# A change to a kernel

A Trainium2 kernel in Tile for eight cores. Each change is traced through the code before it is run; then its result is given, and at the end why.

## The inputs

From the reference program:

~~~python
D_MODEL = 1024
BATCH = 1
SEQ = 512
DEPTH = 1
HG_HEADS = 8
HG_DK = 128
HG_DV = D_MODEL // HG_HEADS
HG_KW = HG_HEADS * HG_DK
HG_VW = HG_HEADS * HG_DV
CHUNK = 64
CV_WIDTH = D_MODEL
CV_GROUPS = 8
CONV_K = 3
PROJ_WIDTHS = (HG_KW, HG_KW, HG_VW, HG_VW, CV_WIDTH, CV_WIDTH, CV_WIDTH, D_MODEL, D_MODEL)
PROJ_W = sum(PROJ_WIDTHS)
SPLIT_IDX = tuple(int(v) for v in np.cumsum(PROJ_WIDTHS)[:-1])
N_KEYS = 128
N_EXPERTS = N_KEYS * N_KEYS
PK_HEADS = 8
PK_DKEY = 256
PK_HALF = PK_DKEY // 2
PK_TOPK = 16
PEER_BLOCK = 128
PLE_DIM = 256
LN_EPS = 1e-5
RMS_EPS = 1e-6
ALPHA = (2.0 * DEPTH) ** 0.25
BETA = (8.0 * DEPTH) ** -0.25
kernel_name = "hybrid_hgrn2_shortconv_peer_deepnorm"
_drawn_inputs = setup_float32
def setup_float32(seed: int = 0) -> dict:
    key = jax.random.key(0)
    ks = jax.random.split(key, 20)
    f32 = jnp.float32
    nrm = lambda k, shape, s: jax.random.normal(k, shape, f32) * s
    return {
        "x": nrm(ks[0], (BATCH, SEQ, D_MODEL), 1.0),
        "p": nrm(ks[1], (DEPTH, BATCH, SEQ, PLE_DIM), 1.0),
        "w_in": nrm(ks[2], (DEPTH, D_MODEL, PROJ_W), D_MODEL ** -0.5),
        "lb_param": nrm(ks[3], (DEPTH + 1, HG_KW), 0.5),
        "hg_norm_g": 1.0 + nrm(ks[4], (DEPTH, HG_VW), 0.02),
        "conv_w": nrm(ks[5], (DEPTH, CONV_K, CV_WIDTH), CONV_K ** -0.5),
        "conv_b": nrm(ks[6], (DEPTH, CV_WIDTH), 0.02),
        "w_branch_a": nrm(ks[7], (DEPTH, HG_VW, D_MODEL), BETA * HG_VW ** -0.5),
        "w_branch_b": nrm(ks[8], (DEPTH, CV_WIDTH, D_MODEL), BETA * CV_WIDTH ** -0.5),
        "w_out": nrm(ks[9], (DEPTH, D_MODEL, D_MODEL), BETA * D_MODEL ** -0.5),
        "ln1_g": 1.0 + nrm(ks[10], (DEPTH, D_MODEL), 0.02),
        "ln1_b": nrm(ks[11], (DEPTH, D_MODEL), 0.02),
        "pk_w_q": nrm(ks[12], (DEPTH, D_MODEL, PK_HEADS * PK_DKEY), D_MODEL ** -0.5),
        "pk_sub_keys": nrm(ks[13], (DEPTH, PK_HEADS, 2, N_KEYS, PK_HALF), PK_HALF ** -0.5),
        "pk_u": nrm(ks[14], (DEPTH, N_EXPERTS, D_MODEL), D_MODEL ** -0.5),
        "pk_v": nrm(ks[15], (DEPTH, N_EXPERTS, D_MODEL), BETA),
        "ln2_g": 1.0 + nrm(ks[16], (DEPTH, D_MODEL), 0.02),
        "ln2_b": nrm(ks[17], (DEPTH, D_MODEL), 0.02),
        "ple_w_gate": nrm(ks[18], (DEPTH, D_MODEL, D_MODEL), D_MODEL ** -0.5),
        "ple_w_proj": nrm(ks[19], (DEPTH, PLE_DIM, D_MODEL), PLE_DIM ** -0.5),
    }
def setup_float32(seed=0):
    import zlib
    import numpy as np
    out = dict(_drawn_inputs(seed))
    spreads = {}
    factors = {'hg_norm_g': 5.348, 'conv_b': 4.018, 'ln2_g': 3.176, 'ln2_b': 3.194}
    for name, (base, spread) in spreads.items():
        noise = np.random.default_rng([zlib.crc32(name.encode()), seed]).standard_normal(out[name].shape)
        drawn = base * np.exp(spread * noise) if base else spread * noise
        out[name] = __import__('jax').numpy.asarray(drawn.astype(out[name].dtype))
    for name, factor in factors.items():
        out[name] = (out[name] * factor).astype(out[name].dtype)
    return out
def setup_inputs():
    return {k: jnp.asarray(v).astype(jnp.bfloat16) for k, v in setup_float32(0).items()}
~~~

## The kernel

This version passes the check below. Parts that the changes do not touch are left out, as marked.

~~~python
import numpy as np
import concourse.bass as bass
from concourse import mybir
from concourse.kernels.custom_comms import mesh
BF = mybir.dt.bfloat16
F32 = mybir.dt.float32
I32 = mybir.dt.int32
F16 = mybir.dt.float16
A = mybir.AluOpType
AF = mybir.ActivationFunctionType
AX = mybir.AxisListType.X
ET = mybir.EngineType
ALPHA = 2.0 ** 0.25
LN_EPS = 1e-5
RMS_EPS = 1e-6
ALL = ("core_a", "core_b", "hbm")
GROUPS = [list(range(8))]
SYNC = mybir.DependencyInfo(mybir.DependencyClass.Sync, mybir.DependencyReason.DATA)
def input_shard_spec():
    return {
        "p": (None, None, ALL, None),
        "lb_param": (None, ALL),
# ... lines 23 to 32 left out
def kernel(tc, ins, outs):
    with tc.manual_schedule(engines={ET.PE, ET.DVE, ET.Activation, ET.Pool, ET.SP}):
        _body(tc, ins, outs)
def _body(tc, ins, outs):
    nc = tc.nc
    V, S, G, T, SY = nc.vector, nc.scalar, nc.gpsimd, nc.tensor, nc.sync
    out = outs[0]
    with (
        tc.tile_pool(name="sb", bufs=1) as sb,
        tc.tile_pool(name="db", bufs=2) as db,
        tc.tile_pool(name="dr", bufs=1, space=bass.MemoryType.DRAM) as dr,
        tc.tile_pool(name="pp", bufs=1, space=bass.MemoryType.PSUM) as pp,
    ):
        def ps(tag, shape=(128, 512), dt=F32):
            return pp.tile(list(shape), dt, name=f"ps{tag}", tag=f"p{tag}")
        def gate(dma, inst):
            tc.add_manual_dep(dma.ins, inst.ins.name, SYNC, reason="hold a bulk load back")
        def f5(name, dt=F32, w=512, keep=False):
            if keep:
                return sb.tile([128, w], dt, name=name)
            return sb.tile([128, w], dt, name=name, tag="f" if dt == F32 else "b", bufs=8 if dt == F32 else 3)
        xs = sb.tile([128, 4, 1024], BF, name="xs", tag="xs")
        xr = ins["x"][0].rearrange("(m p) d -> p m d", p=128)
        vec = sb.tile([8, 128], BF, name="vec")
        vec1 = sb.tile([32, 128], BF, name="vec1")
        wrm = sb.tile([128, 512], BF, name="wrm")
        V.memset(wrm[:], 0.0)
        def warm(n, tag):
            pw = ps(tag)
            for _ in range(n):
                T.matmul(pw[:], lhsT=wrm[:, 0:128], rhs=wrm[:], start=True, stop=True)
        warm(9, 7)
        for lo, hi in ((0, 256), (256, 768), (768, 1024)):
            SY.dma_start(out=xs[:, :, lo:hi], in_=xr[:, :, lo:hi])
        S.dma_start(out=vec[0:2, :], in_=ins["lb_param"][:, :])
        S.dma_start(out=vec[2:3, :], in_=ins["hg_norm_g"][:, :])
        S.dma_start(out=vec[3:6, :], in_=ins["conv_w"][0])
        S.dma_start(out=vec[6:7, :], in_=ins["conv_b"][:, :])
        pid = SY.partition_id()
        wi = sb.tile([128, 8, 1152], BF, name="wi", tag="wi")
        wir = ins["w_in"][0].rearrange("(k p) c -> p k c", p=128)
        GQ, GF, GV, GO, GCB, GCC, GCH, GGA, GGB = range(9)
# ... lines 75 to 77 left out
        w8 = sb.tile([128, 4, 8, 128], BF, name="w8", tag="w8")
        wa, wb = w8[:, 0], w8[:, 1]
        SY.dma_start(out=wb, in_=ins["w_branch_b"][0].rearrange("(k p) c -> p k c", p=128))
        SY.dma_start(out=wa, in_=ins["w_branch_a"][0].rearrange("(k p) c -> p k c", p=128))
        u = sb.tile([128, 16, 1024], BF, name="u", tag="uv")
        ur = ins["pk_u"][0].rearrange("(a p) d -> p a d", p=128)
        def load_u(a):
            return SY.dma_start(out=u[:, a * 2:(a + 1) * 2, :], in_=ur[:, a * 2:(a + 1) * 2, :])
        wo = sb.tile([128, 8, 1024], BF, name="wo", tag="wo")
        wor = ins["w_out"][0].rearrange("(k p) c -> p k c", p=128)
        def load_wo(a):
            return SY.dma_start(out=wo[:, a * 2:(a + 1) * 2, :], in_=wor[:, a * 2:(a + 1) * 2, :])
# ... lines 90 to 94 left out
        ident = sb.tile([128, 128], BF, name="ident")
        G.memset(ident[:], 1.0)
        G.affine_select(ident[:], ident[:], [[1, 128]], A.is_equal, 0.0, base=0, channel_multiplier=-1)
        ident = ident[:]
        identf = sb.tile([128, 128], F32, name="identf")
        V.memset(identf[:], 1.0 / 1024)
        G.affine_select(identf[:], identf[:], [[1, 128]], A.is_equal, 0.0, base=0, channel_multiplier=-1)
        ones128 = sb.tile([128, 128], BF, name="ones128")
        V.memset(ones128[:], 1.0 / 128)
        scanm = sb.tile([128, 8, 64], BF, name="scanm")
        V.memset(scanm[:], 1.0)
        V.memset(scanm[:, :, 0:1], 0.0)
        mask01 = sb.tile([128, 128], BF, name="mask01")
        V.memset(mask01[:], 1.0)
        eps_r = sb.tile([128, 1], F32, name="eps_r")
        V.memset(eps_r[:], RMS_EPS)
        eps_l = sb.tile([128, 1], F32, name="eps_l")
        V.memset(eps_l[:], LN_EPS)
        onef = sb.tile([128, 1], F32, name="onef")
        V.memset(onef[:], 1.0)
        cu = sb.tile([128, 514], F32, name="cu", tag="cu")
# ... lines 116 to 119 left out
        ident16 = sb.tile([128, 128], F16, name="ident16")
        G.tensor_copy(ident16[:], ident)
        pairm = sb.tile([128, 2, 64], F32, name="pairm")
# ... lines 123 to 125 left out
        sel = sb.tile([128, 8, 16], BF, name="sel")
# ... lines 127 to 130 left out
        onesk = sb.tile([128, 128], F32, name="onesk")
        G.memset(onesk[:], 1.0 / 1024)
        xT = sb.tile([128, 8, 512], BF, name="xT", tag="xT")
# ... lines 134 to 143 left out
        cv = sb.tile([128, 8], F32, name="cv")
        V.tensor_copy(cv[:, 0:2], pv[:, 0:2])
        V.tensor_scalar(cv[:, 2:7], pv[:, 2:7], 0.5, None, op0=A.mult)
        c12 = sb.tile([128, 2], F32, name="c12")
        V.tensor_tensor(c12[:, 0:1], cv[:, 0:1], cv[:, 1:2], op=A.subtract)
        S.activation(c12[:, 1:2], c12[:, 0:1], AF.Tanh, scale=0.5)
        c1 = sb.tile([128, 1], F32, name="c1")
        c2 = sb.tile([128, 1], F32, name="c2")
        c2n = sb.tile([128, 1], F32, name="c2n")
# ... lines 153 to 156 left out
        def zmm(z, g, ks):
            for k in ks:
                i = T.matmul(z[:], lhsT=wi[:, k, g * 128:(g + 1) * 128], rhs=xT[:, k, :], start=(k == 0), stop=(k == 7))
            return i
# ... lines 161 to 193 left out
        vv = sb.tile([128, 4, 128], F16, name="vv", tag="s_vv")
# ... lines 195 to 197 left out
        cc = f5("cc")
# ... lines 199 to 204 left out
        ket = sb.tile([128, 4, 128], F16, name="ket", tag="s_ket")
# ... lines 206 to 215 left out
        st = sb.tile([128, 2, 128], F32, name="st")
        sbf = sb.tile([128, 7, 128], F16, name="sbf")
        at = sb.tile([128, 4, 128], F16, name="at", tag="s_at")
# ... lines 219 to 232 left out
        yall = sb.tile([128, 8, 512], BF, name="yall", tag="yall")
        oall = sb.tile([128, 8, 512], F16, name="oall", tag="xs")
        mT = sb.tile([128, 8, 64], BF, name="mT")
# ... lines 236 to 247 left out
        cc3.remote_dma_broadcast_einops(yall[:], yc[:], remote_sem=cc3.sems[0], repeat="R P F -> S P R F")
        cc3.wait_inc(cc3.sems[0], 16, acquire=[yall[:]])
        sq = f5("sq", BF)
        S.activation(sq[:], po_[:], AF.Square)
        def sigm(z, name, keep=False, cut=1):
            t_ = f5(name, keep=keep)
            w = 512 // cut
# ... lines 255 to 283 left out
        cc3.remote_dma_broadcast_einops(oall[:], of[:], remote_sem=cc3.sems[1], repeat="R P F -> S P R F")
        cc3.wait_inc(cc3.sems[1], 16, acquire=[oall[:]])
        S.preload_act_table_set("exp_and_others")
        sga = f5("sga", keep=True)
# ... lines 288 to 295 left out
        xo = sb.tile([128, 512], BF, name="xo", tag="s_at")
# ... lines 297 to 299 left out
        uT = sb.tile([128, 8, 2048], BF, name="uT", tag="uT")
        ucount = [0]
        banks = [6, 7]
        def fill(n, eng=None):
            for _ in range(n):
                a = ucount[0]
# ... lines 306 to 318 left out
        cv1 = sb.tile([128, 32], F32, name="cv1")
        V.tensor_copy(cv1[:], pvb[:])
        gT, bT, gT2, bT2 = (cv1[:, i * 8:(i + 1) * 8] for i in range(4))
# ... lines 322 to 336 left out
        cc3.remote_dma_broadcast_einops(mT[:], mg[:].rearrange("p (s t) -> p s t", s=8), remote_sem=cc3.sems[2], rearrange="R P S F -> S P R F")
        cc3.wait_inc(cc3.sems[2], 16, acquire=[mT[:]])
        cm3.__exit__(None, None, None)
        gate(load_u(1), i_mg)
        load_u(2)
        wq = sb.tile([128, 8, 256], BF, name="wq")
        SY.dma_start(out=wq[:], in_=ins["pk_w_q"][0].rearrange("(k p) c -> p k c", p=128))
        sk = sb.tile([128, 2, 128], BF, name="sk")
        SY.dma_start(out=sk[:], in_=ins["pk_sub_keys"][0, 0].rearrange("s k d -> k s d"))
# ... lines 346 to 354 left out
        stt = sb.tile([128, 2, 2], F32, name="stt")
        halves = [slice(0, 256), slice(256, 512)]
        for j, js in enumerate(halves):
            V.scalar_tensor_tensor(y[:, js], xo[:, js], ALPHA, pm[:, js], op0=A.mult, op1=A.add, accum_out=stt[:, j, 0:1])
        for j, js in enumerate(halves):
            S.activation(ysq[:, js], y[:, js], AF.Square, accum_out=stt[:, j, 1:2])
        fill(1, "V")
        warm(2, 7)
# ... lines 363 to 365 left out
        mv = sb.tile([128, 4], F32, name="mv")
        V.tensor_copy(mv[:, 0:2], pst[:])
        V.scalar_tensor_tensor(mv[:, 2:3], mv[:, 0:1], mv[:, 0:1], mv[:, 1:2], op0=A.mult, op1=A.subtract)
        S.activation(mv[:, 3:4], mv[:, 2:3], AF.Ln, scale=-1.0, bias=eps_l[:])
        S.activation(mv[:, 3:4], mv[:, 3:4], AF.Exp, scale=-0.5)
        yn = f5("yn", F16)
        for js in halves:
            V.tensor_scalar(yn[:, js], y[:, js], mv[:, 0:1], mv[:, 3:4], op0=A.subtract, op1=A.mult)
        fill(1, "S")
        warm(3, 6)
        x1o = sb.tile([128, 2, 4, 64], F16, name="x1o")
        x1T = sb.tile([128, 2, 8, 4, 64], F16, name="x1T", tag="xT")
        pxs = [ps(3, (128, 4, 64), F16), ps(4, (128, 4, 64), F16)]
        for k in range(4):
            for h in range(2):
                hs = slice(h * 64, (h + 1) * 64)
                T.transpose(pxs[h][:, k, :], yn[hs, k * 128:(k + 1) * 128], ident16[hs, hs])
        for k in range(4):
            V.tensor_scalar(x1o[:, 0, k, :], pxs[0][:, k, :], gT[:, k:k + 1], bT[:, k:k + 1], op0=A.mult, op1=A.add)
        for k in range(4):
            i_x1 = S.activation(x1o[:, 1, k, :], pxs[1][:, k, :], AF.Identity, scale=gT[:, 4 + k:5 + k], bias=bT[:, 4 + k:5 + k])
        cmx = tc.collective(replica_groups=GROUPS, shared_outs=[x1T[:, 0], x1T[:, 1]], sems=2, stream="x")
        ccx = cmx.__enter__()
        for h in range(2):
            ccx.remote_dma_broadcast_einops(x1T[:, h].rearrange("p r k t -> p r (k t)"), x1o[:, h].rearrange("p k t -> p (k t)"),
                                            remote_sem=ccx.sems[h], repeat="R P F -> S P R F")
            ccx.wait_inc(ccx.sems[h], 16, acquire=[x1T[:, h]])
        cmx.__exit__(None, None, None)
        S.preload_act_table_set("gelu_and_others")
        gate(load_u(4), i_x1)
        for a in range(5, 8):
            load_u(a)
        wp = w8[:, 2:4].rearrange("p k b c -> p k (b c)")
        SY.dma_start(out=wp, in_=ins["ple_w_proj"][0].rearrange("(k p) c -> p k c", p=128))
        po = sb.tile([64, 256], BF, name="po")
        SY.dma_start(out=po[:], in_=ins["p"][0, 0])
        def prep():
            ppo = ps(0, (128, 2, 64), BF)
            for k in range(2):
                T.transpose(ppo[:, k, :], po[:, k * 128:(k + 1) * 128], ident[0:64, 0:64])
            poT = sb.tile([128, 2, 80], BF, name="poT")
            G.memset(poT[:, :, 64:80], 0.0)
            V.tensor_copy(poT[:, :, 0:64], ppo[:])
            H(1)
            pproj = sb.tile([128, 3, 256], F32, name="pproj")
            for js in ((0, 1), (2,)):
                ppj = ps(js[0] // 2, (128, 2, 256))
                for i, j in enumerate(js):
                    lo = (0, 32, 48)[j]
                    for k in range(2):
                        for n in range(4):
                            T.matmul(ppj[n * 32:(n + 1) * 32, i, :], lhsT=poT[:, k, lo:lo + 32],
                                     rhs=wp[:, k, n * 256:(n + 1) * 256], start=(k == 0), stop=(k == 1), tile_position=(0, n * 32))
                S.activation(pproj[:, js[0]:js[0] + len(js), :], ppj[:, 0:len(js), :], AF.Copy, scale=0.5)
            H(1)
            return pproj
        iorev = sb.tile([128, 2, 128], I32, name="iorev")
        G.iota(iorev[:], [[0, 2], [-1, 128]], base=127, channel_multiplier=0)
        NC = 70
        posrev = sb.tile([128, NC], I32, name="posrev")
# ... lines 426 to 428 left out
        io16 = sb.tile([128, 16], BF, name="io16")
        G.iota(io16[:], [[-1, 16]], base=15, channel_multiplier=0, allow_small_or_imprecise_dtypes=True)
        iotab = sb.tile([128, 128, 16], BF, name="iotab")
        G.iota(iotab[:], [[-1, 128], [0, 16]], base=127, channel_multiplier=0, allow_small_or_imprecise_dtypes=True)
        psk = ps(3, (128, 2, 128), BF)
        for s_ in range(2):
            T.transpose(psk[:, s_, :], sk[:, s_, :], ident)
        skT = sb.tile([128, 2, 128], BF, name="skT")
        V.tensor_copy(skT[:], psk[:])
# ... lines 438 to 442 left out
        qhT = sb.tile([128, 2, 4, 8, 16], F16, name="qhT", tag="cu")
# ... lines 444 to 448 left out
        for s_ in range(2):
            S.activation(qhT[:, s_].rearrange("p q r t -> p r q t"), pqh[s_][:].rearrange("p (r q t) -> p r q t", r=8, q=4), AF.Copy)
        v = sb.tile([128, 16, 1024], BF, name="v", tag="uv")
        vr = ins["pk_v"][0].rearrange("(a p) d -> p a d", p=128)
        hT = sb.tile([128, 16, 512], BF, name="hT", tag="wo")
        hs_ = {"n": 0}
        def H(n=2):
            for _ in range(n):
                a, half = divmod(hs_["n"], 2)
                if a >= 16:
                    return
                hs_["n"] += 1
                if half == 0:
                    if ucount[0] <= a:
                        fill(a + 1 - ucount[0], "S")
                    hs_["ph"] = ps(2 + a % 2)
                ph = hs_["ph"]
                for k in range(half * 4, half * 4 + 4):
                    i_ = T.matmul(ph[:], lhsT=uT[:, k, a * 128:(a + 1) * 128], rhs=x1T[:, k // 4, :, k % 4, :], start=(k == 0), stop=(k == 7))
                if half == 1:
                    S.activation(hT[:, a, :], ph[:], AF.Gelu)
                    if a % 2 == 1:
                        b = a // 2
                        gate(SY.dma_start(out=v[:, b * 2:(b + 1) * 2, :], in_=vr[:, b * 2:(b + 1) * 2, :]), i_)
# ... lines 473 to 482 left out
        def topk(q):
            i = q % 2
            sp = db.tile([128, 2, 128], I32, name="sp")
# ... lines 486 to 488 left out
            tp = db.tile([128, 2, 16], F32, name="tp")
            sr = db.tile([128, 2, 128], F32, name="sr")
# ... lines 491 to 499 left out
            cd = db.tile([128, NC], F32, name="cd")
# ... lines 501 to 505 left out
            iv = db.tile([128, 2, 16], I32, name="iv")
            V.tensor_scalar(iv[:], tp[:].bitcast(I32), 127, None, op0=A.bitwise_and)
            yield
            cp = db.tile([128, NC], I32, name="cp")
# ... lines 510 to 512 left out
            t16 = db.tile([128, 16], F32, name="t16")
            cr = db.tile([128, NC], F32, name="cr")
# ... lines 515 to 520 left out
            nb_ = db.tile([128, 2], F32, name="nb_")
            V.tensor_scalar(nb_[:, 0:1], t16[:, 0:1], -0.5, None, op0=A.mult)
            tw = db.tile([128, 16], F32, name="tw")
            S.activation(tw[:], t16[:], AF.Tanh, scale=0.5, bias=nb_[:, 0:1])
            yield
            ab = db.tile([128, 2, 16], I32, name="ab")
# ... lines 527 to 530 left out
            ivb = db.tile([128, 2, 16], BF, name="ivb")
            V.tensor_copy(ivb[:], iv[:])
            yield
            eq = db.tile([128, 2, 16, 16], BF, name="eq")
# ... lines 535 to 539 left out
            isel = db.tile([128, 2, 16], F32, name="isel")
            V.reduce_sum(isel[:], eq[:], axis=AX)
            yield
            den = db.tile([128, 16], F32, name="den")
            V.tensor_scalar(den[:], tw[:], -1.0, 1.0, op0=A.mult, op1=A.add)
            yield
            pk = db.tile([128, 16, 3], BF, name="pk")
# ... lines 547 to 555 left out
            pr = db.tile([16, 8, 48], BF, name="pr", bufs=4)
# ... lines 557 to 573 left out
        scr = sb.tile([128, 4, 128, 16], BF, name="scr", tag="wi")
        grs = [sb.tile([128, 2, 8, 16, 16], BF, name=f"grs{i}", tag=t_) for i, t_ in enumerate(("xs", "yall"))]
        ens = [None] * 4
        gr = [None] * 4
        def entr(qq):
            pen = ps(4 + qq, (128, 2, 3, 16), BF)
            for i in range(2):
                pv_ = prs[qq * 2 + i][:].rearrange("t r (k w) -> t w (r k)", w=3)
                for w_ in range(3):
                    T.transpose(pen[:, i, w_, :], pv_[:, w_, :], ident[0:16, 0:16])
            en = db.tile([128, 2, 3, 16], BF, name="en")
            V.tensor_copy(en[:], pen[:])
            ens[qq * 2], ens[qq * 2 + 1] = en[:, 0], en[:, 1]
        def onehot(q, part=None):
            if part is None:
                for i in range(3):
# ... lines 590 to 599 left out
        def gmat(q, t4):
            ea, ebt, gs = scr[:, 0], scr[:, 1], scr[:, 2 + q % 2]
            pg = ps((6, 7, 0, 1)[t4], (128, 4, 128))
            for t in range(4):
                T.matmul(pg[:, t, :], lhsT=ebt[:, :, t4 * 4 + t], rhs=ea[:, :, t4 * 4 + t], start=True, stop=True)
            S.activation(gs[:, :, t4 * 4:t4 * 4 + 4].rearrange("p i t -> p t i"), pg[:], AF.Copy)
        def gsend(q):
            g_ = grs[q // 2][:, q % 2]
            mesh.tile_mesh_alltoall_device(tc, g_.rearrange("p r i t -> p r (i t)"), scr[:, 2 + q % 2].rearrange("p (c i) t -> p c (i t)", c=8),
                                           replica_groups=GROUPS, stream=f"g{q}")
            gr[q] = g_
        hv = hT[:].rearrange("p a (r q t) -> p a r q t", r=8, q=4)
        pqs = sb.tile([128, 2, 16, 8, 16], BF, name="pqs", tag="w8")
        def pmul(q, lo, hi):
            V.tensor_tensor(pqs[:, q % 2, lo:hi], hv[:, lo:hi, :, q, :], gr[q][:, :, lo:hi, :].rearrange("p r i t -> p i r t"), op=A.mult)
        def h2():
            H(2)
        def fh():
            H(1)
            fill(2, "S")
            H(1)
        pproj = None
        inter((topk(0), topk(1)), 13, [fh] * 5)
        fill(16, "S")
        inter((topk(2), topk(3)), 13, [h2, h2, lambda: entr(0), h2, h2])
        pproj = prep()
        onehot(0)
        H(4)
# ... lines 628 to 642 left out
        late = sb.tile([128, 16384], BF, name="late", tag="uT")
        wg = late[:, 0:8192].rearrange("p (k c) -> p k c", k=8)
        wgr = ins["ple_w_gate"][0].rearrange("(k p) c -> p k c", p=128)
        x2Ts = [sb.tile([128, 8, 32], BF, name=f"x2T{i}") for i in range(3)]
        for t_ in x2Ts[1:]:
            G.memset(t_[:, :, 16:32], 0.0)
        S.preload_act_table_set("natural_log_exp_and_others")
        lst = {}
        gbr = sb.tile([128, 2, 8, 32], BF, name="gbr")
        G.tensor_copy(gbr[:], cv1[:, 16:32].rearrange("p (s k) -> p s k", s=2).unsqueeze(3).broadcast_to([128, 2, 8, 32]))
        catr = sb.tile([128, 2, 4, 32], F32, name="catr")
        G.memset(catr[:], 0.0)
        def pv_mm(q, lo, hi):
            for i in range(lo, hi):
                h, a = divmod(i, 16)
                if a == 0:
                    lst["py"] = ps((4 if q % 2 == 0 else 2) + h)
                i_ = T.matmul(lst["py"][:], lhsT=pqs[:, q % 2, a].rearrange("p r t -> p (r t)"), rhs=v[:, a, h * 512:(h + 1) * 512],
                              start=(a == 0), stop=(a == 15))
                if a == 15:
                    reduce_(q, h)
            return i_
        rys = [late[:, 14336 + i * 1024:15360 + i * 1024].rearrange("p (h f) -> p h f", h=2) for i in range(2)]
        def reduce_(q, h):
            yv = late[:, 12288 + (q % 2) * 1024 + h * 512:12288 + (q % 2) * 1024 + (h + 1) * 512]
            S.activation(yv, lst["py"][:], AF.Copy)
            mesh.tile_mesh_alltoall_device(tc, rys[q % 2][:, h, :], yv, "R (S t) f -> S (R t) f", {"S": 8, "t": 16},
                                           replica_groups=GROUPS, stream=f"r{q}{h}")
        def ysum(q, h):
            if h == 0:
                lst["sy"] = ps(0, (128, 8, 16))
            for b in range(4):
                T.matmul(lst["sy"][:, h * 4 + b, :], lhsT=rys[q % 2][:, h, b * 128:(b + 1) * 128], rhs=sel, start=True, stop=True)
        def bt(ap, w):
            return ap.unsqueeze(w).broadcast_to([128, 8, 16])
        def ln2(q):
            z = db.tile([128, 8, 16], F32, name="z")
            lst["z"] = z
            sq2 = db.tile([128, 8, 16], F32, name="sq2")
            cat = db.tile([128, 2, 16], F32, name="cat")
            V.scalar_tensor_tensor(z[:], x1o[:].rearrange("p h k t -> p (h k) t")[:, :, q * 16:(q + 1) * 16], ALPHA, lst["sy"][:],
                                   op0=A.mult, op1=A.add)
            S.activation(sq2[:], z[:], AF.Square)
            V.reduce_sum(cat[:, 0, :], z[:].rearrange("p b t -> p t b"), axis=AX)
            V.reduce_sum(cat[:, 1, :], sq2[:].rearrange("p b t -> p t b"), axis=AX)
            lst["cat"] = cat
        def ln2b(q):
            z = lst["z"]
            pst2 = ps(1, (128, 2, 16))
            T.matmul(pst2[:], lhsT=onesk[:], rhs=lst["cat"][:], start=True, stop=True)
            m2 = db.tile([128, 3, 16], F32, name="m2")
            V.tensor_copy(m2[:, 0:2, :], pst2[:])
            V.tensor_tensor(m2[:, 2, :], m2[:, 0, :], m2[:, 0, :], op=A.mult)
            V.tensor_tensor(m2[:, 1, :], m2[:, 1, :], m2[:, 2, :], op=A.subtract)
            S.activation(m2[:, 1, :], m2[:, 1, :], AF.Ln, bias=eps_l[:])
            S.activation(m2[:, 1, :], m2[:, 1, :], AF.Exp, scale=-0.5)
            V.tensor_tensor(z[:], z[:], bt(m2[:, 0, :], 1), op=A.subtract)
            V.tensor_tensor(z[:], z[:], bt(gT2, 2), op=A.mult)
            V.tensor_tensor(z[:], z[:], bt(m2[:, 1, :], 1), op=A.mult)
            xt, lo = ((x2Ts[0], 0), (x2Ts[0], 16), (x2Ts[1], 0))[q]
            V.tensor_tensor(xt[:, :, lo:lo + 16], z[:], bt(bT2, 2), op=A.add)
        def gate_mm(j, half):
            xt = x2Ts[j]
            if half == 0:
                lst["px2"], lst["pgt"] = ps(7, (128, 256)), ps(6, (128, 256))
            px2, pgt = lst["px2"], lst["pgt"]
            for k in range(half * 4, half * 4 + 4):
                for n in range(4):
                    T.matmul(pgt[n * 32:(n + 1) * 32, :], lhsT=xt[:, k, :], rhs=wg[:, k, n * 256:(n + 1) * 256],
                             start=(k == 0), stop=(k == 7), tile_position=(0, n * 32))
            for n in range(4):
                T.matmul(px2[n * 32:(n + 1) * 32, half * 128:(half + 1) * 128], lhsT=xt[:, n * 2 + half, :], rhs=ident,
                         start=True, stop=True, tile_position=(0, n * 32))
        def outg(j):
            gate_mm(j, 0)
            gate_mm(j, 1)
            sgt = db.tile([128, 256], F32, name="sgt")
            V.tensor_scalar(sgt[:], lst["pgt"][:], -40.0, None, op0=A.max)
            S.activation(sgt[:], sgt[:], AF.Exp, scale=-1.0)
            S.activation(sgt[:], sgt[:], AF.Ln, bias=onef[:])
            S.activation(sgt[:], sgt[:], AF.Exp, scale=-1.0)
            lst["sgt"] = sgt
        def outf(j, part):
            sgt = lst["sgt"]
            if part == 0:
                V.scalar_tensor_tensor(sgt[:], sgt[:], 2.0, pproj[:, j, :], op0=A.mult, op1=A.mult)
                lst["fo"] = db.tile([128, 256], BF, name="fo")
            else:
                V.tensor_tensor(lst["fo"][:], sgt[:], lst["px2"][:], op=A.add)
        def send(j):
            fo = lst["fo"]
            lo, rows = ((0, 32), (32, 16), (48, 16))[j]
            fall = late[:, 8192 + (j % 2) * 2048:10240 + (j % 2) * 2048].rearrange("p (r c) -> p r c", r=8)
            mesh.tile_mesh_allgather_device(tc, fall, fo[:], "R P F -> S P R F", replica_groups=GROUPS, stream=f"f{j}")
            ov = out[0].rearrange("(r x) c -> x r c", r=8)[lo:lo + rows]
            for n in range(4):
                (SY if n % 2 == 0 or j < 2 else S).dma_start(out=ov[:, :, n * 256:(n + 1) * 256], in_=fall[n * 32:n * 32 + rows, :, :])
        def ld_wg(k, i_):
            gate(SY.dma_start(out=wg[:, k * 2:k * 2 + 2, :], in_=wgr[:, k * 2:k * 2 + 2, :]), i_)
        ld_wg(0, pv_mm(0, 0, 12))
        for t4 in range(4):
# ... lines 744 to 750 left out
        for q in range(1, 4):
            pmul(q + 1, 0, 16) if q < 3 else None
            pv_mm(q, 0, 4)
            if q == 1:
# ... lines 755 to 759 left out
            ysum(q - 1, 1)
            ln2(q - 1)
            pv_mm(q, 12, 20)
            ln2b(q - 1)
            pv_mm(q, 20, 28)
            if q == 2:
                outg(0)
                outf(0, 0)
                outf(0, 1)
            pv_mm(q, 28, 32)
            if q == 2:
                send(0)
        outg(1)
        gw, bw, gg, bg = (ps(t_, (128, 2, 256))[:, 0] for t_ in (2, 3, 4, 5))
        for half in range(2):
            for k in range(half * 4, half * 4 + 4):
                for n in range(4):
                    T.matmul(gw[n * 32:(n + 1) * 32, :], lhsT=gbr[:, 0, k, :], rhs=wg[:, k, n * 256:(n + 1) * 256],
                             start=(k == 0), stop=(k == 7), tile_position=(0, n * 32))
        ysum(3, 0)
        ysum(3, 1)
        z = db.tile([128, 8, 16], F32, name="z")
        sq2 = db.tile([128, 8, 16], F32, name="sq2")
        cat = db.tile([128, 2, 16], F32, name="cat")
        V.scalar_tensor_tensor(z[:], x1o[:].rearrange("p h k t -> p (h k) t")[:, :, 48:64], ALPHA, lst["sy"][:], op0=A.mult, op1=A.add)
        S.activation(sq2[:], z[:], AF.Square)
        V.tensor_tensor(x2Ts[2][:, :, 0:16], z[:], bt(gT2, 2), op=A.mult)
        V.reduce_sum(cat[:, 0, :], z[:].rearrange("p b t -> p t b"), axis=AX)
        V.reduce_sum(cat[:, 1, :], sq2[:].rearrange("p b t -> p t b"), axis=AX)
        V.tensor_copy(catr[:, :, :, 0:16], cat[:].unsqueeze(2).broadcast_to([128, 2, 4, 16]))
        outf(1, 0)
        outf(1, 1)
        send(1)
        for k in range(8):
            for n in range(4):
                T.matmul(bw[n * 32:(n + 1) * 32, :], lhsT=gbr[:, 1, k, :], rhs=wg[:, k, n * 256:(n + 1) * 256],
                         start=(k == 0), stop=(k == 7), tile_position=(0, n * 32))
        gate_mm(2, 0)
        pst3 = ps(1, (128, 2))
        for i in range(2):
            T.matmul(pst3[:, i:i + 1], lhsT=catr[:, i].rearrange("p n t -> p (n t)"), rhs=onesk[:, 0:1], start=True, stop=True)
        gate_mm(2, 1)
        for i, o_ in enumerate((gg, bg)):
            for k in range(2):
                for n in range(4):
                    T.matmul(o_[n * 32:(n + 1) * 32, k * 128:(k + 1) * 128], lhsT=gbr[:, i, n * 2 + k, :], rhs=ident,
                             start=True, stop=True, tile_position=(0, n * 32))
        m3 = db.tile([128, 4], F32, name="m3")
        V.tensor_copy(m3[:, 0:2], pst3[:])
        V.scalar_tensor_tensor(m3[:, 2:3], m3[:, 0:1], m3[:, 0:1], m3[:, 1:2], op0=A.mult, op1=A.subtract)
        S.activation(m3[:, 3:4], m3[:, 2:3], AF.Ln, scale=-1.0, bias=eps_l[:])
        S.activation(m3[:, 3:4], m3[:, 3:4], AF.Exp, scale=-0.5)
        S.preload_act_table_set("exp_and_others")
        V.tensor_scalar(m3[:, 0:1], m3[:, 0:1], -1.0, None, op0=A.mult)
        gws = f5("gws", w=256)
        V.tensor_scalar(gws[:], gw, m3[:, 0:1], None, op0=A.mult)
        t1 = f5("t1", w=256)
        V.tensor_tensor(t1[:], gws[:], lst["pgt"][:], op=A.add)
        V.scalar_tensor_tensor(t1[:], t1[:], m3[:, 3:4], bw, op0=A.mult, op1=A.add)
        t3 = f5("t3", w=256)
        S.activation(t1[:], t1[:], AF.Tanh, scale=0.5)
        V.tensor_scalar(gws[:], gg, m3[:, 0:1], None, op0=A.mult)
        V.tensor_tensor(t3[:], gws[:], lst["px2"][:], op=A.add)
        V.scalar_tensor_tensor(t3[:], t3[:], m3[:, 3:4], bg, op0=A.mult, op1=A.add)
        V.scalar_tensor_tensor(t1[:], t1[:], 1.0, pproj[:, 2, :], op0=A.add, op1=A.mult)
        fo = db.tile([128, 256], BF, name="fo")
        V.tensor_tensor(fo[:], t1[:], t3[:], op=A.add)
        lst["fo"] = fo
        send(2)
~~~

## The check

Each version is built for the chip and then run in the instruction-level simulator with its race detector on. The run must end, and the outputs must be finite and agree with the reference within bounds. A version can fail by a data race, a semaphore race, a deadlock, NaN or inf, wrong values, a read of memory that it has not written, or a refusal by the build. The simulator fills memory that was never written with NaN and refuses most reads of bytes that still belong to an earlier tile. Tile gives a tile its slot at its first write; tiles of one tag take their slots in the order in which the code first writes them, while other ready work may be reordered; a deadlock over slots is found when the kernel is built.

## Change 1, to the kernel above

~~~diff
--- before.py
+++ after.py
@@ -403,20 +403,17 @@
             ppo = ps(0, (128, 2, 64), BF)
             for k in range(2):
                 T.transpose(ppo[:, k, :], po[:, k * 128:(k + 1) * 128], ident[0:64, 0:64])
-            poT = sb.tile([128, 2, 80], BF, name="poT")
-            G.memset(poT[:, :, 64:80], 0.0)
-            V.tensor_copy(poT[:, :, 0:64], ppo[:])
+            poT = sb.tile([128, 2, 64], BF, name="poT")
+            V.tensor_copy(poT[:], ppo[:])
             H(1)
-            pproj = sb.tile([128, 3, 256], F32, name="pproj")
-            for js in ((0, 1), (2,)):
-                ppj = ps(js[0] // 2, (128, 2, 256))
-                for i, j in enumerate(js):
-                    lo = (0, 32, 48)[j]
-                    for k in range(2):
-                        for n in range(4):
-                            T.matmul(ppj[n * 32:(n + 1) * 32, i, :], lhsT=poT[:, k, lo:lo + 32],
-                                     rhs=wp[:, k, n * 256:(n + 1) * 256], start=(k == 0), stop=(k == 1), tile_position=(0, n * 32))
-                S.activation(pproj[:, js[0]:js[0] + len(js), :], ppj[:, 0:len(js), :], AF.Copy, scale=0.5)
+            pproj = sb.tile([128, 2, 256], F32, name="pproj")
+            ppj = ps(0, (128, 2, 256))
+            for j in range(2):
+                for k in range(2):
+                    for n in range(4):
+                        T.matmul(ppj[n * 32:(n + 1) * 32, j, :], lhsT=poT[:, k, j * 32:(j + 1) * 32],
+                                 rhs=wp[:, k, n * 256:(n + 1) * 256], start=(k == 0), stop=(k == 1), tile_position=(0, n * 32))
+            S.activation(pproj[:], ppj[:], AF.Copy, scale=0.5)
             H(1)
             return pproj
         iorev = sb.tile([128, 2, 128], I32, name="iorev")
@@ -643,15 +640,25 @@
         late = sb.tile([128, 16384], BF, name="late", tag="uT")
         wg = late[:, 0:8192].rearrange("p (k c) -> p k c", k=8)
         wgr = ins["ple_w_gate"][0].rearrange("(k p) c -> p k c", p=128)
-        x2Ts = [sb.tile([128, 8, 32], BF, name=f"x2T{i}") for i in range(3)]
-        for t_ in x2Ts[1:]:
-            G.memset(t_[:, :, 16:32], 0.0)
-        S.preload_act_table_set("natural_log_exp_and_others")
+        x2Ts = [sb.tile([128, 8, 32], BF, name=f"x2T{i}") for i in range(2)]
+        S.preload_act_table_set("exp_and_others")
         lst = {}
-        gbr = sb.tile([128, 2, 8, 32], BF, name="gbr")
-        G.tensor_copy(gbr[:], cv1[:, 16:32].rearrange("p (s k) -> p s k", s=2).unsqueeze(3).broadcast_to([128, 2, 8, 32]))
-        catr = sb.tile([128, 2, 4, 32], F32, name="catr")
-        G.memset(catr[:], 0.0)
+        gbr = sb.tile([128, 8, 2, 16], BF, name="gbr")
+        G.tensor_copy(gbr[:], cv1[:, 16:32].rearrange("p (s k) -> p k s", s=2).unsqueeze(3).broadcast_to([128, 8, 2, 16]))
+        msk = sb.tile([128, 32], F32, name="msk")
+        G.tensor_tensor(msk[:], ident[:, 0:32], ident[:, 32:64], op=A.add)
+        G.tensor_tensor(msk[:], msk[:], ident[:, 64:96], op=A.add)
+        G.tensor_tensor(msk[:], msk[:], ident[:, 96:128], op=A.add)
+        mab = sb.tile([128, 2], F32, name="mab")
+        V.reduce_sum(mab[:], msk[:].rearrange("p (s t) -> p s t", s=2), axis=AX)
+        V.tensor_scalar(mab[:, 0:1], mab[:, 0:1], -1.0 / 16, None, op0=A.mult)
+        mbb = sb.tile([128, 32], BF, name="mbb")
+        V.tensor_scalar(mbb[:], mab[:, 1:2].broadcast_to([128, 32]), 1.0 / 16, None, op0=A.mult)
+        cat3 = sb.tile([128, 2, 32], F32, name="cat3")
+        mhalf = sb.tile([128, 16], F32, name="mhalf")
+        G.memset(mhalf[:], -0.5)
+        eps8 = sb.tile([128, 1], F32, name="eps8")
+        G.memset(eps8[:], 8 * LN_EPS)
         def pv_mm(q, lo, hi):
             for i in range(lo, hi):
                 h, a = divmod(i, 16)
@@ -662,12 +669,23 @@
                 if a == 15:
                     reduce_(q, h)
             return i_
+        falls = [late[:, 8192 + j * 2048:10240 + j * 2048].rearrange("p (r c) -> p r c", r=8) for j in range(2)]
         rys = [late[:, 14336 + i * 1024:15360 + i * 1024].rearrange("p (h f) -> p h f", h=2) for i in range(2)]
         def reduce_(q, h):
             yv = late[:, 12288 + (q % 2) * 1024 + h * 512:12288 + (q % 2) * 1024 + (h + 1) * 512]
             S.activation(yv, lst["py"][:], AF.Copy)
-            mesh.tile_mesh_alltoall_device(tc, rys[q % 2][:, h, :], yv, "R (S t) f -> S (R t) f", {"S": 8, "t": 16},
-                                           replica_groups=GROUPS, stream=f"r{q}{h}")
+            if q < 3:
+                mesh.tile_mesh_alltoall_device(tc, rys[q % 2][:, h, :], yv, "R (S t) f -> S (R t) f", {"S": 8, "t": 16},
+                                               replica_groups=GROUPS, stream=f"r{q}{h}")
+                return
+            if h == 0:
+                lst["cm"] = tc.collective(replica_groups=GROUPS, shared_outs=[rys[1][:, 0, :], rys[1][:, 1, :], falls[0], falls[1][0:64], falls[1][64:128]],
+                                          sems=5, stream="tail")
+                lst["cc"] = lst["cm"].__enter__()
+            cc_ = lst["cc"]
+            cc_.remote_dma_broadcast_einops(rys[1][:, h, :], yv, remote_sem=cc_.sems[h], rearrange="R (S t) f -> S (R t) f",
+                                            sizes={"S": 8, "t": 16})
+            cc_.wait_inc(cc_.sems[h], 16, acquire=[rys[1][:, h, :]])
         def ysum(q, h):
             if h == 0:
                 lst["sy"] = ps(0, (128, 8, 16))
@@ -679,10 +697,13 @@
             z = db.tile([128, 8, 16], F32, name="z")
             lst["z"] = z
             sq2 = db.tile([128, 8, 16], F32, name="sq2")
-            cat = db.tile([128, 2, 16], F32, name="cat")
+            lo = (q - 2) * 16
+            cat = db.tile([128, 2, 16], F32, name="cat") if q < 2 else cat3[:, :, lo:lo + 16]
             V.scalar_tensor_tensor(z[:], x1o[:].rearrange("p h k t -> p (h k) t")[:, :, q * 16:(q + 1) * 16], ALPHA, lst["sy"][:],
                                    op0=A.mult, op1=A.add)
             S.activation(sq2[:], z[:], AF.Square)
+            if q >= 2:
+                V.tensor_tensor(x2Ts[1][:, :, lo:lo + 16], z[:], bt(gT2, 2), op=A.mult)
             V.reduce_sum(cat[:, 0, :], z[:].rearrange("p b t -> p t b"), axis=AX)
             V.reduce_sum(cat[:, 1, :], sq2[:].rearrange("p b t -> p t b"), axis=AX)
             lst["cat"] = cat
@@ -693,50 +714,26 @@
             m2 = db.tile([128, 3, 16], F32, name="m2")
             V.tensor_copy(m2[:, 0:2, :], pst2[:])
             V.tensor_tensor(m2[:, 2, :], m2[:, 0, :], m2[:, 0, :], op=A.mult)
-            V.tensor_tensor(m2[:, 1, :], m2[:, 1, :], m2[:, 2, :], op=A.subtract)
-            S.activation(m2[:, 1, :], m2[:, 1, :], AF.Ln, bias=eps_l[:])
-            S.activation(m2[:, 1, :], m2[:, 1, :], AF.Exp, scale=-0.5)
+            V.scalar_tensor_tensor(m2[:, 1, :], m2[:, 1, :], LN_EPS, m2[:, 2, :], op0=A.add, op1=A.subtract)
+            G.tensor_tensor(m2[:, 1, :], m2[:, 1, :], mhalf[:], op=A.pow)
             V.tensor_tensor(z[:], z[:], bt(m2[:, 0, :], 1), op=A.subtract)
             V.tensor_tensor(z[:], z[:], bt(gT2, 2), op=A.mult)
             V.tensor_tensor(z[:], z[:], bt(m2[:, 1, :], 1), op=A.mult)
-            xt, lo = ((x2Ts[0], 0), (x2Ts[0], 16), (x2Ts[1], 0))[q]
-            V.tensor_tensor(xt[:, :, lo:lo + 16], z[:], bt(bT2, 2), op=A.add)
+            V.tensor_tensor(x2Ts[0][:, :, q * 16:(q + 1) * 16], z[:], bt(bT2, 2), op=A.add)
         def gate_mm(j, half):
-            xt = x2Ts[j]
             if half == 0:
-                lst["px2"], lst["pgt"] = ps(7, (128, 256)), ps(6, (128, 256))
-            px2, pgt = lst["px2"], lst["pgt"]
+                lst["pg"] = ps(6 + j, (128, 2, 256))
+            xt, pg = x2Ts[j], lst["pg"]
             for k in range(half * 4, half * 4 + 4):
                 for n in range(4):
-                    T.matmul(pgt[n * 32:(n + 1) * 32, :], lhsT=xt[:, k, :], rhs=wg[:, k, n * 256:(n + 1) * 256],
+                    T.matmul(pg[n * 32:(n + 1) * 32, 0, :], lhsT=xt[:, k, :], rhs=wg[:, k, n * 256:(n + 1) * 256],
                              start=(k == 0), stop=(k == 7), tile_position=(0, n * 32))
             for n in range(4):
-                T.matmul(px2[n * 32:(n + 1) * 32, half * 128:(half + 1) * 128], lhsT=xt[:, n * 2 + half, :], rhs=ident,
+                T.matmul(pg[n * 32:(n + 1) * 32, 1, half * 128:(half + 1) * 128], lhsT=xt[:, n * 2 + half, :], rhs=ident,
                          start=True, stop=True, tile_position=(0, n * 32))
-        def outg(j):
-            gate_mm(j, 0)
-            gate_mm(j, 1)
-            sgt = db.tile([128, 256], F32, name="sgt")
-            V.tensor_scalar(sgt[:], lst["pgt"][:], -40.0, None, op0=A.max)
-            S.activation(sgt[:], sgt[:], AF.Exp, scale=-1.0)
-            S.activation(sgt[:], sgt[:], AF.Ln, bias=onef[:])
-            S.activation(sgt[:], sgt[:], AF.Exp, scale=-1.0)
-            lst["sgt"] = sgt
-        def outf(j, part):
-            sgt = lst["sgt"]
-            if part == 0:
-                V.scalar_tensor_tensor(sgt[:], sgt[:], 2.0, pproj[:, j, :], op0=A.mult, op1=A.mult)
-                lst["fo"] = db.tile([128, 256], BF, name="fo")
-            else:
-                V.tensor_tensor(lst["fo"][:], sgt[:], lst["px2"][:], op=A.add)
-        def send(j):
-            fo = lst["fo"]
-            lo, rows = ((0, 32), (32, 16), (48, 16))[j]
-            fall = late[:, 8192 + (j % 2) * 2048:10240 + (j % 2) * 2048].rearrange("p (r c) -> p r c", r=8)
-            mesh.tile_mesh_allgather_device(tc, fall, fo[:], "R P F -> S P R F", replica_groups=GROUPS, stream=f"f{j}")
-            ov = out[0].rearrange("(r x) c -> x r c", r=8)[lo:lo + rows]
-            for n in range(4):
-                (SY if n % 2 == 0 or j < 2 else S).dma_start(out=ov[:, :, n * 256:(n + 1) * 256], in_=fall[n * 32:n * 32 + rows, :, :])
+        def store(j, n, eng):
+            ov = out[0].rearrange("(r x) c -> x r c", r=8)[j * 32:(j + 1) * 32]
+            eng.dma_start(out=ov[:, :, n * 256:(n + 1) * 256], in_=falls[j][n * 32:(n + 1) * 32, :, :])
         def ld_wg(k, i_):
             gate(SY.dma_start(out=wg[:, k * 2:k * 2 + 2, :], in_=wgr[:, k * 2:k * 2 + 2, :]), i_)
         ld_wg(0, pv_mm(0, 0, 12))
@@ -760,69 +757,72 @@
             ysum(q - 1, 1)
             ln2(q - 1)
             pv_mm(q, 12, 20)
-            ln2b(q - 1)
+            if q < 3:
+                ln2b(q - 1)
             pv_mm(q, 20, 28)
-            if q == 2:
-                outg(0)
-                outf(0, 0)
-                outf(0, 1)
             pv_mm(q, 28, 32)
-            if q == 2:
-                send(0)
-        outg(1)
-        gw, bw, gg, bg = (ps(t_, (128, 2, 256))[:, 0] for t_ in (2, 3, 4, 5))
-        for half in range(2):
-            for k in range(half * 4, half * 4 + 4):
-                for n in range(4):
-                    T.matmul(gw[n * 32:(n + 1) * 32, :], lhsT=gbr[:, 0, k, :], rhs=wg[:, k, n * 256:(n + 1) * 256],
-                             start=(k == 0), stop=(k == 7), tile_position=(0, n * 32))
+        cc_ = lst["cc"]
+        gate_mm(0, 0)
+        gate_mm(0, 1)
+        pg0 = lst["pg"]
+        sg0 = f5("sg0", w=256)
+        S.activation(sg0[:], pg0[:, 0], AF.Tanh, scale=0.5)
+        V.scalar_tensor_tensor(sg0[:], sg0[:], 1.0, pproj[:, 0, :], op0=A.add, op1=A.mult)
+        fo0 = f5("fo0", BF, w=256)
+        V.tensor_tensor(fo0[:], sg0[:], pg0[:, 1], op=A.add)
+        cc_.remote_dma_broadcast_einops(falls[0], fo0[:], remote_sem=cc_.sems[2], repeat="R P F -> S P R F")
+        pgw = ps(2, (128, 2, 256))
+        for k in range(8):
+            for n in range(4):
+                T.matmul(pgw[n * 32:(n + 1) * 32, 0, :], lhsT=gbr[:, k].rearrange("p s t -> p (s t)"), rhs=wg[:, k, n * 256:(n + 1) * 256],
+                         start=(k == 0), stop=(k == 7), tile_position=(0, n * 32))
+        for k in range(2):
+            for n in range(4):
+                T.matmul(pgw[n * 32:(n + 1) * 32, 1, k * 128:(k + 1) * 128], lhsT=gbr[:, n * 2 + k].rearrange("p s t -> p (s t)"), rhs=ident,
+                         start=True, stop=True, tile_position=(0, n * 32))
+        gws = f5("gws", BF)
+        S.activation(gws[:], pgw[:].rearrange("p a b -> p (a b)"), AF.Copy)
         ysum(3, 0)
         ysum(3, 1)
-        z = db.tile([128, 8, 16], F32, name="z")
-        sq2 = db.tile([128, 8, 16], F32, name="sq2")
-        cat = db.tile([128, 2, 16], F32, name="cat")
-        V.scalar_tensor_tensor(z[:], x1o[:].rearrange("p h k t -> p (h k) t")[:, :, 48:64], ALPHA, lst["sy"][:], op0=A.mult, op1=A.add)
-        S.activation(sq2[:], z[:], AF.Square)
-        V.tensor_tensor(x2Ts[2][:, :, 0:16], z[:], bt(gT2, 2), op=A.mult)
-        V.reduce_sum(cat[:, 0, :], z[:].rearrange("p b t -> p t b"), axis=AX)
-        V.reduce_sum(cat[:, 1, :], sq2[:].rearrange("p b t -> p t b"), axis=AX)
-        V.tensor_copy(catr[:, :, :, 0:16], cat[:].unsqueeze(2).broadcast_to([128, 2, 4, 16]))
-        outf(1, 0)
-        outf(1, 1)
-        send(1)
-        for k in range(8):
-            for n in range(4):
-                T.matmul(bw[n * 32:(n + 1) * 32, :], lhsT=gbr[:, 1, k, :], rhs=wg[:, k, n * 256:(n + 1) * 256],
-                         start=(k == 0), stop=(k == 7), tile_position=(0, n * 32))
-        gate_mm(2, 0)
-        pst3 = ps(1, (128, 2))
+        ln2(3)
+        pbb = ps(3, (128, 2, 256))
+        for n in range(4):
+            ns = slice(n * 32, (n + 1) * 32)
+            T.matmul(pbb[ns].rearrange("p a b -> p (a b)"), lhsT=mbb[ns], rhs=gws[ns], start=True, stop=True, tile_position=(n * 32, n * 32))
+        gate_mm(1, 0)
+        pst2, pst3 = ps(1, (128, 32)), ps(5, (128, 2))
+        T.matmul(pst3[:, 1:2], lhsT=onesk[:], rhs=eps8[:], start=True, stop=False)
         for i in range(2):
-            T.matmul(pst3[:, i:i + 1], lhsT=catr[:, i].rearrange("p n t -> p (n t)"), rhs=onesk[:, 0:1], start=True, stop=True)
-        gate_mm(2, 1)
-        for i, o_ in enumerate((gg, bg)):
-            for k in range(2):
-                for n in range(4):
-                    T.matmul(o_[n * 32:(n + 1) * 32, k * 128:(k + 1) * 128], lhsT=gbr[:, i, n * 2 + k, :], rhs=ident,
-                             start=True, stop=True, tile_position=(0, n * 32))
-        m3 = db.tile([128, 4], F32, name="m3")
-        V.tensor_copy(m3[:, 0:2], pst3[:])
-        V.scalar_tensor_tensor(m3[:, 2:3], m3[:, 0:1], m3[:, 0:1], m3[:, 1:2], op0=A.mult, op1=A.subtract)
-        S.activation(m3[:, 3:4], m3[:, 2:3], AF.Ln, scale=-1.0, bias=eps_l[:])
-        S.activation(m3[:, 3:4], m3[:, 3:4], AF.Exp, scale=-0.5)
-        S.preload_act_table_set("exp_and_others")
-        V.tensor_scalar(m3[:, 0:1], m3[:, 0:1], -1.0, None, op0=A.mult)
-        gws = f5("gws", w=256)
-        V.tensor_scalar(gws[:], gw, m3[:, 0:1], None, op0=A.mult)
+            T.matmul(pst3[:, i:i + 1], lhsT=cat3[:, i].unsqueeze(1).broadcast_to([128, 4, 32]), rhs=onesk[:, 0:1], start=(i == 0), stop=True)
+        T.matmul(pst2[:], lhsT=onesk[:], rhs=cat3[:, 0], start=True, stop=True)
+        gate_mm(1, 1)
+        m3 = sb.tile([128, 4], F32, name="m3")
+        V.tensor_scalar(m3[:, 0:1], pst3[:, 0:1], -1.0, None, op0=A.mult)
+        V.scalar_tensor_tensor(m3[:, 1:2], pst3[:, 0:1], m3[:, 0:1], pst3[:, 1:2], op0=A.mult, op1=A.add)
+        G.tensor_tensor(m3[:, 2:3], m3[:, 1:2], mhalf[:, 0:1], op=A.pow)
+        ngm = sb.tile([128, 32], BF, name="ngm")
+        V.tensor_scalar(ngm[:], pst2[:], mab[:, 0:1], None, op0=A.mult)
+        pg1 = lst["pg"]
+        for n in range(4):
+            ns = slice(n * 32, (n + 1) * 32)
+            T.matmul(pg1[ns].rearrange("p a b -> p (a b)"), lhsT=ngm[ns], rhs=gws[ns], start=False, stop=True, tile_position=(n * 32, n * 32),
+                     skip_group_check=True)
+        cc_.wait_inc(cc_.sems[2], 16, acquire=[falls[0]])
+        for n in range(4):
+            store(0, n, SY)
         t1 = f5("t1", w=256)
-        V.tensor_tensor(t1[:], gws[:], lst["pgt"][:], op=A.add)
-        V.scalar_tensor_tensor(t1[:], t1[:], m3[:, 3:4], bw, op0=A.mult, op1=A.add)
+        V.scalar_tensor_tensor(t1[:], pg1[:, 0], m3[:, 2:3], pbb[:, 0], op0=A.mult, op1=A.add)
+        S.activation(t1[:], t1[:], AF.Tanh, scale=0.5)
         t3 = f5("t3", w=256)
-        S.activation(t1[:], t1[:], AF.Tanh, scale=0.5)
-        V.tensor_scalar(gws[:], gg, m3[:, 0:1], None, op0=A.mult)
-        V.tensor_tensor(t3[:], gws[:], lst["px2"][:], op=A.add)
-        V.scalar_tensor_tensor(t3[:], t3[:], m3[:, 3:4], bg, op0=A.mult, op1=A.add)
-        V.scalar_tensor_tensor(t1[:], t1[:], 1.0, pproj[:, 2, :], op0=A.add, op1=A.mult)
-        fo = db.tile([128, 256], BF, name="fo")
-        V.tensor_tensor(fo[:], t1[:], t3[:], op=A.add)
-        lst["fo"] = fo
-        send(2)
+        V.scalar_tensor_tensor(t3[:], pg1[:, 1], m3[:, 2:3], pbb[:, 1], op0=A.mult, op1=A.add)
+        V.scalar_tensor_tensor(t1[:], t1[:], 1.0, pproj[:, 1, :], op0=A.add, op1=A.mult)
+        fo1 = f5("fo1", BF, w=256)
+        V.tensor_tensor(fo1[:], t1[:], t3[:], op=A.add)
+        hp = [slice(0, 64), slice(64, 128)]
+        for i in range(2):
+            cc_.remote_dma_broadcast_einops(falls[1][hp[i]], fo1[hp[i]], remote_sem=cc_.sems[3 + i], repeat="R P F -> S P R F")
+        for i in range(2):
+            cc_.wait_inc(cc_.sems[3 + i], 16, acquire=[falls[1][hp[i]]])
+            store(1, 2 * i, SY)
+            store(1, 2 * i + 1, S)
+        lst["cm"].__exit__(None, None, None)
~~~

### Trace

1. The hunks, in order.
   - `prep`: `poT` becomes [128,2,64], `pproj` [128,2,256], `ppj` one bank in tag p0.
   - Constants: two `x2Ts`, new `gbr`, `msk`, `mab`, `mbb`, `cat3`, `mhalf`, `eps8`; `catr` goes.
   - `falls` and `reduce_`: one collective "tail", five semaphores, slices of `late`.
   - `ln2`/`ln2b`: `cat3`, `x2Ts[1]`, a Pool `pow`.
   - `gate_mm`: one tile `pg` [128,2,256] in tag p6 or p7 replaces two; `store` replaces `send`.
   - Tail: `pgw` p2, `pbb` p3, `pst2` p1, `pst3` p5, output in two blocks of 32 rows.

2. `prep`. Is the end of `poT` read unwritten? `lo` was 48 with width 32, reaching 80; now `j * 32` gives 0:32 and 32:64, and `V.tensor_copy(poT[:], ppo[:])` fills all 64. Each `ppj` row is 2*256*4 = 2048 B, one bank. For j=0 the order is k=0, n=0..3 with start, then k=1 adding. Only then does j=1 start, clearing bits of a finished sum whose data stays. Closed by the loop order `for j`, `for k`.

3. Constants. `msk[p,t]` is 1 where p % 32 = t. The two sums over 16 give 1 for p%32<16 and for p%32>=16. Then `mab[:,0]` is -1/16 on rows of the first kind, and `mbb` is 1/16 on the second. `gbr` orders columns as 16 of g, 16 of b, matching those masks. All of it is in SBUF, so Pool is allowed; the Trainium skill does not say how Pool treats `pow`.

4. Collective space. `falls` covers columns 8192:12288, `yv` 12288:14336, `rys` 14336:16384 of `late`, disjoint. `sems[0..4]` each get one send and one wait of 16: r3 halves, `falls[0]`, and two halves of `falls[1]`. `rys[1]` was last read by `ysum(1, ...)` in trip q=2, before q=3 sends into it. Names: `lst["cc"]` is set at q=3, a=15, h=0, before the tail reads it. No semaphore is shared by two of these sends.

5. Statistics. At q=3, `ln2(2)` writes `cat3[:, :, 0:16]` and `x2Ts[1][:, :, 0:16]`; in the tail `ln2(3)` writes 16:32. Both precede the 32-wide reads. `ln2b` runs for q-1 = 0 and 1 only, filling `x2Ts[0]` 0:32. Every column has a writer.

6. `gate_mm`: does an accumulation survive its two halves? `ps(6 + j, (128, 2, 256))` puts the gate sum in columns 0:256 and the transposed copy in 256:512 of the same 2 KiB bank. The first call, half 0, quadrant n:
   - k=0, `start=True`: clears the bank's bits in the quadrant, writes 0:256, sets them.
   - k=1..3: add.
   - copy into 256:384, `start=True, stop=True`.

   The Trainium skill's PSUM page states that a first_mm matmul clears the bits of the whole 2 KiB bank over the quadrants it writes, data untouched. So bits 0:256 are now clear while the sum is unfinished. In half 1, k=4 has `start=False`, finds clear bits, and overwrites the sum of k=0..3; k=5..7 add. `pg0[:, 0]` therefore holds only k=4..7, half of the 1024-long contraction. The old code had `px2` in p7 and `pgt` in p6, so its copies cleared another bank. TensorE writes land in issue order, so this does not depend on a schedule.

7. Consequence for block 0. `sg0` is a Tanh of a gate missing four of eight k slices. `fo0` is finite and wrong on rows 0:32 of every 64-row shard.

8. Block 1. `gate_mm(1, 0)` and `gate_mm(1, 1)` repeat this, and the last copy into 384:512 clears the bits of 0:384 again. Then `T.matmul(pg1[ns]..., rhs=gws[ns], start=False, ..., skip_group_check=True)` spans 0:512: it overwrites 0:384 with the mean correction alone and adds only in 384:512. The gate sum and half of the copied rows vanish. `skip_group_check` cannot restore bits.

9. `pst3`. The eps matmul starts column 1, then i=0 starts column 0 in the same bank and clears column 1's bit, then i=1 without start overwrites. The eps term (8e-5/8 = 1e-5) is lost. Beside a variance of order one this is too small to show in the values alone.

10. Vector operands. `V.scalar_tensor_tensor(m3[:, 1:2], pst3[:, 0:1], m3[:, 0:1], pst3[:, 1:2], ...)` has two PSUM tensor inputs; so do the `t1` and `t3` lines with `pg1` and `pbb`. The PSUM page allows one: a second is read as zeros on trn2, without an error. Under that reading `m3[:, 1:2]` becomes -mean², and a power of -0.5 of it would not be finite. Whether the build refuses such an operand, or the simulator reads the value normally, the printed lines do not show.

11. The diagonal matmuls, `tile_position=(n * 32, n * 32)`. Four row tiles write one bank (`pbb`, then `pg1`). Could they collide? The measured collision in the skill's PSUM page is for one bank × quadrant; here n writes partitions 32n:32n+32, four different quadrants. The same page also quotes vendor guidance that different row tiles may not access one bank at the same time, so a weaker doubt remains. Banks p2, p3, p5 are otherwise reused after `py` tiles already evacuated by `reduce_`.

12. Weighing. Step 6 is certain on every schedule, given written-bits that are followed: the gate loses half its contraction in block 0, and block 1 loses more. Step 10 is a second serious fault, whose effect could be NaN, a refusal, or nothing if the value is read. Step 11 is only possible. Step 9 hardly matters to the values. A check on the interleaved groups might speak earlier. The forecast is finite outputs far from the reference.

Verdict before the run: it gives wrong values (chance of passing: 14 in 100).

### Result

The version was refused by the build.

~~~text
AssertionError: matmul: the stationary operand (lhsT) lowers to [[64, 128], [0, 4], [1, 32]], which must be a [K, M] pattern with exactly one free dimension (got 3 dims including the partition dim); slice or rearrange lhsT so its free dims merge (the compiler back end: "RHS AP can only have one free dimension")
~~~

## Trying a fix

The refused operand is `cat3[:, i].unsqueeze(1).broadcast_to([128, 4, 32])`: `cat3` rows hold 2*32 = 64 elements, so partitions step [64, 128], the broadcast adds [0, 4] and the tokens [1, 32]. Steps 0 and 1 cannot merge, while lhsT may have one free dimension. The change replaced the filled `catr` by this view. With the two 128-column matmuls kept, a repair must supply 128 adjacent columns; a filled `catr` copied from `cat3` does that. No other printed lhsT broadcasts. The refusal hid the faults of steps 6, 8, 9 and 10, which would still break the numbers. Each PSUM sum, correction included, must therefore finish before another start in its bank and quadrant, and every Vector operation needs at most one PSUM tensor input.

~~~diff
--- before.py
+++ after.py
@@ -656,4 +656,5 @@
         V.tensor_scalar(mbb[:], mab[:, 1:2].broadcast_to([128, 32]), 1.0 / 16, None, op0=A.mult)
         cat3 = sb.tile([128, 2, 32], F32, name="cat3")
+        catr = sb.tile([128, 2, 4, 32], F32, name="catr")
         mhalf = sb.tile([128, 16], F32, name="mhalf")
         G.memset(mhalf[:], -0.5)
@@ -728,8 +729,15 @@
                 for n in range(4):
                     T.matmul(pg[n * 32:(n + 1) * 32, 0, :], lhsT=xt[:, k, :], rhs=wg[:, k, n * 256:(n + 1) * 256],
-                             start=(k == 0), stop=(k == 7), tile_position=(0, n * 32))
-            for n in range(4):
-                T.matmul(pg[n * 32:(n + 1) * 32, 1, half * 128:(half + 1) * 128], lhsT=xt[:, n * 2 + half, :], rhs=ident,
-                         start=True, stop=True, tile_position=(0, n * 32))
+                             start=(k == 0), stop=(k == 7 and j == 0), tile_position=(0, n * 32))
+        def copy_mm(j, cor=None):
+            xt, pg = x2Ts[j], lst["pg"]
+            for half in range(2):
+                for n in range(4):
+                    ns = slice(n * 32, (n + 1) * 32)
+                    T.matmul(pg[ns, 1, half * 128:(half + 1) * 128], lhsT=xt[:, n * 2 + half, :], rhs=ident,
+                             start=True, stop=(cor is None), tile_position=(0, n * 32))
+                    if cor is not None:
+                        T.matmul(pg[ns, 1, half * 128:(half + 1) * 128], lhsT=cor[0][ns], rhs=cor[1][ns, 256 + half * 128:384 + half * 128],
+                                 start=False, stop=True, tile_position=(n * 32, n * 32))
         def store(j, n, eng):
             ov = out[0].rearrange("(r x) c -> x r c", r=8)[j * 32:(j + 1) * 32]
@@ -765,4 +773,5 @@
         gate_mm(0, 0)
         gate_mm(0, 1)
+        copy_mm(0)
         pg0 = lst["pg"]
         sg0 = f5("sg0", w=256)
@@ -790,14 +799,20 @@
             ns = slice(n * 32, (n + 1) * 32)
             T.matmul(pbb[ns].rearrange("p a b -> p (a b)"), lhsT=mbb[ns], rhs=gws[ns], start=True, stop=True, tile_position=(n * 32, n * 32))
+        pbs = f5("pbs")
+        S.activation(pbs[:], pbb[:].rearrange("p a b -> p (a b)"), AF.Copy)
+        V.tensor_copy(catr[:], cat3[:].unsqueeze(2).broadcast_to([128, 2, 4, 32]))
         gate_mm(1, 0)
         pst2, pst3 = ps(1, (128, 32)), ps(5, (128, 2))
-        T.matmul(pst3[:, 1:2], lhsT=onesk[:], rhs=eps8[:], start=True, stop=False)
         for i in range(2):
-            T.matmul(pst3[:, i:i + 1], lhsT=cat3[:, i].unsqueeze(1).broadcast_to([128, 4, 32]), rhs=onesk[:, 0:1], start=(i == 0), stop=True)
+            if i == 1:
+                T.matmul(pst3[:, 1:2], lhsT=onesk[:], rhs=eps8[:], start=True, stop=False)
+            T.matmul(pst3[:, i:i + 1], lhsT=catr[:, i].rearrange("p n t -> p (n t)"), rhs=onesk[:, 0:1], start=(i == 0), stop=True)
         T.matmul(pst2[:], lhsT=onesk[:], rhs=cat3[:, 0], start=True, stop=True)
         gate_mm(1, 1)
         m3 = sb.tile([128, 4], F32, name="m3")
-        V.tensor_scalar(m3[:, 0:1], pst3[:, 0:1], -1.0, None, op0=A.mult)
-        V.scalar_tensor_tensor(m3[:, 1:2], pst3[:, 0:1], m3[:, 0:1], pst3[:, 1:2], op0=A.mult, op1=A.add)
+        ms = sb.tile([128, 2], F32, name="ms")
+        V.tensor_copy(ms[:], pst3[:])
+        V.tensor_scalar(m3[:, 0:1], ms[:, 0:1], -1.0, None, op0=A.mult)
+        V.scalar_tensor_tensor(m3[:, 1:2], ms[:, 0:1], m3[:, 0:1], ms[:, 1:2], op0=A.mult, op1=A.add)
         G.tensor_tensor(m3[:, 2:3], m3[:, 1:2], mhalf[:, 0:1], op=A.pow)
         ngm = sb.tile([128, 32], BF, name="ngm")
@@ -806,14 +821,14 @@
         for n in range(4):
             ns = slice(n * 32, (n + 1) * 32)
-            T.matmul(pg1[ns].rearrange("p a b -> p (a b)"), lhsT=ngm[ns], rhs=gws[ns], start=False, stop=True, tile_position=(n * 32, n * 32),
-                     skip_group_check=True)
+            T.matmul(pg1[ns, 0, :], lhsT=ngm[ns], rhs=gws[ns, 0:256], start=False, stop=True, tile_position=(n * 32, n * 32))
+        copy_mm(1, (ngm, gws))
         cc_.wait_inc(cc_.sems[2], 16, acquire=[falls[0]])
         for n in range(4):
             store(0, n, SY)
         t1 = f5("t1", w=256)
-        V.scalar_tensor_tensor(t1[:], pg1[:, 0], m3[:, 2:3], pbb[:, 0], op0=A.mult, op1=A.add)
+        V.scalar_tensor_tensor(t1[:], pg1[:, 0], m3[:, 2:3], pbs[:, 0:256], op0=A.mult, op1=A.add)
         S.activation(t1[:], t1[:], AF.Tanh, scale=0.5)
         t3 = f5("t3", w=256)
-        V.scalar_tensor_tensor(t3[:], pg1[:, 1], m3[:, 2:3], pbb[:, 1], op0=A.mult, op1=A.add)
+        V.scalar_tensor_tensor(t3[:], pg1[:, 1], m3[:, 2:3], pbs[:, 256:512], op0=A.mult, op1=A.add)
         V.scalar_tensor_tensor(t1[:], t1[:], 1.0, pproj[:, 1, :], op0=A.add, op1=A.mult)
         fo1 = f5("fo1", BF, w=256)
~~~

`catr` merges to 128 columns and adds 1 KiB per partition, which the smaller `pproj` alone gives back. Every sum and its correction now closes before the next start in its quadrant, so `skip_group_check` is no longer needed. `ms` and `pbs` leave one PSUM input per Vector operation. Remaining risks are Pool `pow`, the diagonal 32-row tiles of step 11, a slot in tag "f" for `pbs`, and ordering in the new collective. A pass is somewhat likelier than not. Chance of passing: 57 in 100.

The patched version passed the check.

The run confirms that `catr` is accepted and that the patched version passes; it was not run on a chip. The patch cures the fault. It gives up the interleaving of copies with gate halves: block 1's copies now follow `ngm`. "which would still break the numbers" is not shown for each step: step 9's loss is about 1e-5, and step 10 left its effect open. No run tested the `gate_mm`, eps or `pbs` hunks alone. "must supply 128 adjacent columns" is too strict: the message asks for one free dimension, which columns at any single step meet, as `ebt[:, :, t4 * 4 + t]` does in this kernel.

## Why change 1 failed

The rule that decides the case is in the build's message: the stationary operand must be a [K, M] pattern with exactly one free dimension. Before the change `catr` met it, because its four copies lay side by side in each partition and `rearrange("p n t -> p (n t)")` merged them into one run.

A second rule governs the new tail, although no run reached it unpatched. The Trainium skill's PSUM page says that a starting matmul clears the written-bits of the whole bank in the quadrants it writes, so a later `start=False` overwrites an unfinished sum there. The first kernel was protected by `pgt` and `px2` in separate banks.

On a chip. The build refuses this version, so no program exists and nothing reaches a chip.

The trace in hindsight. No step examined the failing operand. Step 9 looked at the same `pst3` matmuls, but only at their start flags; step 5 checked who writes `cat3`, not the pattern in which it is read. A broadcast view was taken for a legal `lhsT` without writing out its steps and counts. The removed `catr` copy, with its rearrange, showed what had kept the operand flat.

Steps 6 to 8 concern a second fault that the refused build never reached, so no run shows its effect. The patched version avoids it by finishing each gate sum before any copy starts in its bank and quadrant. It also moves the eps matmul after the first column of `pst3` and copies `pst3` and `pbb` to SBUF, which removes the doubts of steps 9 and 10. Step 8 is wrong in one detail: columns 256:384 are half of the copied columns on every partition, not half of the copied rows. Pool's `pow` and the diagonal tile positions of step 11 stayed as they were, and the check passed with them; that pass does not settle the doubt of step 11 for a chip.

Step 12 forecast finite wrong values and thought of a check on the interleaved groups and of a refusal for step 10's operands, without first checking every new operand against the build.

To carry over. When a change replaces a materialised matmul operand by a broadcast view, write out the view's steps and counts: the stationary operand must merge to a single free dimension, and a step-0 repeat outside a longer run does not.
